# A change to a kernel

A Trainium2 kernel in raw Bass. Each change is traced through the code before it is run; then its result is given, and at the end why.

## The inputs

From the reference program:

~~~python
D_MODEL = 1024
BATCH = 1
SEQ = 256
DEPTH = 2
N_MEM = 256
D_MIX = D_MODEL
HGRN_DK = 128
HGRN_DV = 128
HGRN_WIDTH = D_MIX // 2
HGRN_HEADS = HGRN_WIDTH // HGRN_DV
HGRN_KW = HGRN_HEADS * HGRN_DK
FOX_DH = 64
FOX_WIDTH = D_MIX - HGRN_WIDTH
FOX_HEADS = FOX_WIDTH // FOX_DH
CHUNK = 64
Q_BLOCK = 128
D_FF = 2816
CROSS_HEADS = 4
CROSS_DH = D_MODEL // CROSS_HEADS
EPS = 1e-6
N_IN = 2 * HGRN_KW + 2 * HGRN_WIDTH + 3 * FOX_WIDTH + FOX_HEADS
SB_HEADS = 4
SB_HEAD_DIM = 64
RET_HEADS = 4
RET_QK_DIM = 64
RET_V_DIM = 128
RET_CHUNK = 128
ROPE_BASE = 10000.0
POOL_GROUPS = 4
POOL_GROUP_DIM = 64
POOL_WINDOWS = (2, 4, 8, 16)
N_BRANCHES = 3
SB_W = SB_HEADS * SB_HEAD_DIM
RET_QK_W = RET_HEADS * RET_QK_DIM
RET_V_W = RET_HEADS * RET_V_DIM
POOL_W = POOL_GROUPS * POOL_GROUP_DIM
SPLITS = (SB_W, SB_W, SB_W, RET_QK_W, RET_QK_W, RET_V_W, RET_V_W, POOL_W, N_BRANCHES * D_MODEL)
D_IN = SB_W * 3 + RET_QK_W * 2 + RET_V_W * 2 + POOL_W + N_BRANCHES * D_MODEL
def setup_inputs(seed=0):
    out = dict(first_inputs(seed))
    for name, value in second_inputs(seed + 1).items():
        if name != "x":
            out[name + "_2"] = value
    return out
def setup_inputs(seed=0):
    import zlib
    import numpy as np
    out = dict(_drawn_inputs(seed))
    spreads = {}
    factors = {'cross_norm': 6.251,
     'mem_norm': 3.914,
     'g_ffn1_2': 4.267,
     'pool_scale_2': 21.243,
     'g_ffn2_2': 35.432,
     'g_final_2': 23.091,
     'g_mix_2': 4.209}
    for name, (base, spread) in spreads.items():
        noise = np.random.default_rng([zlib.crc32(name.encode()), seed]).standard_normal(out[name].shape)
        drawn = base * np.exp(spread * noise) if base else spread * noise
        out[name] = __import__('jax').numpy.asarray(drawn.astype(out[name].dtype))
    for name, factor in factors.items():
        out[name] = (out[name] * factor).astype(out[name].dtype)
    return out
~~~

## The kernel

This version passes the check below. Parts that the changes do not touch are left out, as marked.

~~~python
from contextlib import ExitStack
import numpy as np
import concourse.bass as bass
from concourse import mybir
F32 = mybir.dt.float32
F32R = mybir.dt.float32r
I32 = mybir.dt.int32
ALU = mybir.AluOpType
ACT = mybir.ActivationFunctionType
AX = mybir.AxisListType.X
P = 128
SEQ, DM, DFF, DEPTH = 256, 1024, 2816, 2
TB = SEQ // P
# ... lines 14 to 29 left out
A_K = A_IN + 15
A_V = A_K + 4
A_OUT = A_V + 4
# ... lines 33 to 52 left out
X_HEADS, X_D = 8, 64
C_HEADS, C_D = 4, 256
PIECES = 2 * TB
# ... lines 56 to 59 left out
TABLES = (dict(level=128 * len(LEVELS), reset=256, fox_mask=384, ones=256),
          dict(neg_later=128, neg_ones=128, strict=128, cos=64, sin=64, decay=1024, pool=1536))
CONST_AT = {name: (sum(list(t.values())[:n]), cols) for t in TABLES for n, (name, cols) in enumerate(t.items())}
N_CONST = max(sum(t.values()) for t in TABLES)
def constants():
    c = np.zeros((2, P, N_CONST), np.float32)
    def part(name):
        at, cols = CONST_AT[name]
        return c[0 if name in TABLES[0] else 1][:, at:at + cols]
    i = np.arange(P)
    s, t = i[:, None], i[None, :]
    for n, m in enumerate(LEVELS):
# ... lines 72 to 78 stand in the diff
    part("strict")[:] = s < t
    half = 32
    freq = np.float32(10000.0) ** (-np.arange(half, dtype=np.float32) / half)
    ang = np.arange(SEQ, dtype=np.float32)[:, None] * freq[None, :]
    for name, f in (("cos", np.cos), ("sin", np.sin)):
        part(name)[:] = f(ang).reshape(TB, P, half).transpose(1, 0, 2).reshape(P, TB * half)
    for h, head in enumerate(HEAD_ORDER):
        g = np.log(1.0 - 2.0 ** (-5.0 - head))
        for o in range(2):
            d = t + o * P - s
            w = np.where(d >= 0, np.exp(np.maximum(d, 0) * g), 0.0) * 64 ** -0.5
            part("decay")[:, (h * 2 + o) * P:(h * 2 + o + 1) * P] = w
    for n, win in enumerate(POOL_WINDOWS):
        for m, (sb, tb) in enumerate(((0, 0), (0, 1), (1, 1))):
            S, T = s + sb * P, t + tb * P
            count = np.minimum(T + 1, win)
            w = ((S <= T) & (S > T - win)) / count - (S == T)
            part("pool")[:, (n * 3 + m) * P:(n * 3 + m + 1) * P] = w
    return c[0], c[1], np.eye(P, dtype=np.float32)
def build(nc, x, mem, gains, table_a, table_b, eye, lb, out_norm, f_bias, w_pool, pool_scale, W, out):
    with ExitStack() as ctx:
        def sb(name, shape, dt=F32):
            return ctx.enter_context(nc.sbuf_tensor(name, shape, dt))
        def sem(name):
            return ctx.enter_context(nc.semaphore(name))
        raw = sb("raw", [P, RING, 4, 512])
        whi = sb("whi", [P, RING, 4, 512], F32R)
        wlo = sb("wlo", [P, RING, 4, 512], F32R)
        xres = sb("xres", [P, TB, DM])
        xn = sb("xn", [P, TB, DM])
        hT = sb("hT", [P, KT, 2, TB, P], F32R)
        hT_hi, hT_lo = (hT[:, :, v].rearrange("p k t c -> p t k c") for v in range(2))
        gain = sb("gain", [P, DM])
        silu_g = sb("silu_g", [P, TB, 256])
        prod = sb("prod", [P, TB, 256])
        aT_hi = sb("aT_hi", [P, 2, TB, P], F32R)
        aT_lo = sb("aT_lo", [P, 2, TB, P], F32R)
        ident = sb("ident", [P, P])
        cst = sb("cst", [P, N_CONST])
        stat = sb("stat", [P, 2, 3, TB])
        lbt = sb("lbt", [P, DEPTH, H_HEADS])
        lbw = sb("lbw", [P, 3, H_HEADS])
# ... lines 121 to 127 stand in the diff
        fbias = sb("fbias", [8, DEPTH])
        wpool = sb("wpool", [64, DEPTH, 4, 64])
        wpool_l = sb("wpool_l", [64, 4, 64])
        pscale = sb("pscale", [P, DEPTH, 2])
        sst = sb("sst", [P, 5, 16])
        hst = sb("hst", [P, 3, 8])
        arena = sb("arena", [P, 18432])
# ... lines 135 to 141 left out
        (memx_, zf, hq, hk, hv, hg, fq, fk, fv, cum, tmp1, tmp2, lev2, att, attx, fpT, fcs) = take(
            2048, *[1024] * 11, 2048, 1024, 512, 512, 1024)
        memx = memx_.rearrange("p (t d) -> p t d", t=TB)
        fsc, fp = lev2[:, 0:1024], lev2[:, 1024:2048]
# ... lines 146 to 149 left out
        fin = sst[:, 0, :]
        ones_row, busy = prod[0:1, 0, 0:P], lev2[:, 0:P]
        GAIN_BANKS = (1, 3)
        LAST_ORDER = (0, 2, 1, 3)
# ... lines 154 to 160 stand in the diff
        HEAD_BANKS = ((0, 2), (5, 6))
        Q_BANKS = ((4, 5), (1, 3))
        CROSS_TURN = ((1, 3), (4, 7))
        KV_BANKS = ((4, 1), (0, 4), (1, 0), (4, 1))
# ... lines 165 to 168 left out
        ps = ctx.enter_context(nc.psum_tensor("ps", [P, 8, 512], F32))
        ACC, G, TR = 0, 4, 6
# ... lines 171 to 209 left out
        turn_lo = sem("turn_lo")
# ... lines 211 to 220 left out
        sstep = sem("sstep")
        lb_abs, lb_sp = sem("lb_abs"), sem("lb_sp")
        att_zero, h_sp, h_gate, h_sp2 = sem("att_zero"), sem("h_sp"), sem("h_gate"), sem("h_sp2")
        h_key, h_query, h_inv = sem("h_key"), sem("h_query"), sem("h_inv")
# ... lines 225 to 231 stand in the diff
        r_rot, r_turn, r_kT, r_score, r_dec, r_out, r_sq, r_sum, r_rms, r_y, r_yT, r_hi, r_lo = (
            sem(f"r_{n}") for n in ("rot", "turn", "kT", "score", "dec", "out", "sq", "sum", "rms", "y", "yT", "hi", "lo"))
        s_score, s_sp, s_fail, s_after, s_sum, s_exp, s_w, s_out, s_hi, s_lo = (
            sem(f"s_{n}") for n in ("score", "sp", "fail", "after", "sum", "exp", "w", "out", "hi", "lo"))
# ... lines 236 to 272 left out
            def step(ins):
                count[0] += 1
                ins.then_inc(done, 1)
                eng.wait_ge(done, base + count[0])
# ... lines 277 to 279 left out
        def _(sp):
# ... lines 281 to 285 left out
            def cols(a, b_):
                def parts(slot):
                    v = slot.rearrange("p k (t n) -> p k t n", t=2)
                    return [(v[:, :, t, :], src.rearrange("(k p) n -> p k n", p=P)) for t, src in enumerate((a, b_))]
# ... lines 290 to 295 left out
            def ffn(b, l, off, e):
                wg, wu, wd = W[b, e, "gate"], W[b, e, "up"], W[b, e, "down"]
                def gate_up(off, c, step):
                    for k in range(2):
                        if b == l == off == 0:
# ... lines 301 to 304 left out
                            for half in range(2):
                                at = k * 512 + half * 256
                                for t, w in enumerate((wg, wu)):
# ... lines 308 to 324 left out
            for l in range(DEPTH):
                ffn(0, l, A_FFN1, 0)
                w = W["w_in"]
                for n, c0 in enumerate((1536, 512, 0, None, 2048, 2560, 3072, 1024)):
# ... lines 329 to 359 left out
        def _(pool):
            pool.dma_start(ident[:, :], eye).then_inc(ident_loaded, 16)
            for l in range(DEPTH):
# ... lines 363 to 366 left out
                pool.wait_ge(h_cum, l + 1)
# ... lines 368 to 380 left out
                pool.tensor_tensor(o3, o3, hst[:, 2, :].unsqueeze(2).broadcast_to([P, 8, P]), ALU.mult).then_inc(pstep, 1)
                pool.wait_ge(pstep, 2 * l + 1)
                pool.tensor_tensor(o3, o3, onorm_l[:, :].unsqueeze(1).broadcast_to([P, 8, P]), ALU.mult).then_inc(pstep, 1)
# ... lines 384 to 392 left out
        def _(act):
# ... lines 394 to 406 left out
            def squares(src, n, add=None, junk=(sq_junk[:, 0:DM], sq_junk[:, DM:2 * DM])):
                st = stat[:, 1 if add is None else 0]
                for t in range(TB):
                    if add is not None:
                        act.wait_ge(x_ready, PIECES * add + 2 + t + 1)
# ... lines 412 to 414 left out
            def block_squares(n, add, t):
                act.wait_ge(x_ready, PIECES * add + 2 + t + 1)
# ... lines 417 to 449 left out
            def next_gain(b, n, T):
                act.wait_ge(xn_ready, PIECES * (xn_no(b, T) + 1))
                act.dma_start(gain[:, :], gains[n + 1:n + 2, :].broadcast_to([P, DM])).then_inc(gain_loaded, 16)
# ... lines 453 to 458 left out
            def row_out(r, bank=TR):
                act.wait_ge(row_made, r + 1)
                act.activation(rms_row, ps[:, bank, 0:SEQ], ACT.Copy).then_inc(row_ready, 1)
            def ffn(b, l, off, e, T, n, add):
# ... lines 463 to 473 left out
                def up_low(step, u, c=0):
                    wait_unit(act, b, l, u, c)
                    act.wait_ge(act_lo, FF_STEPS * f + step)
                    act.activation(prod[:, :, :], ps[:, G + 2:G + 4, SEQ:2 * SEQ], ACT.Copy).then_inc(up_rest, 1)
# ... lines 478 to 504 left out
                if (b, l, e) == (0, DEPTH - 1, 1):
                    act.wait_ge(xn_ready, PIECES * (T + 1))
                    act.dma_start(final_gain, gains[n + 1:n + 2, :].broadcast_to([P, DM])).then_inc(final_gain_loaded, 16)
                    act.dma_start(gain[:, :], gains[n + 2:n + 3, :].broadcast_to([P, DM])).then_inc(gain_loaded, 16)
# ... lines 509 to 546 left out
            def banks_out(b, l, u, banks, dst):
                wait_unit(act, b, l, u + 1)
                for n, bank in enumerate(banks):
# ... lines 550 to 556 left out
            for l in range(DEPTH):
# ... lines 558 to 591 left out
                for h in range(H_HEADS):
                    apart = act.activation(lev2[:, h * SEQ:(h + 1) * SEQ], tmp2[:, h * SEQ:(h + 1) * SEQ], ACT.Abs, bias=lb_l[:, 2, h:h + 1])
# ... lines 594 to 597 left out
                for h in range(H_HEADS):
                    act.activation(hk[:, h * SEQ:(h + 1) * SEQ], hk[:, h * SEQ:(h + 1) * SEQ], ACT.Exp, scale=-1.0,
# ... lines 600 to 632 left out
                split_hi(0, l, A_K + 3)
                act.wait_ge(h_sum, l + 1)
                act.activation(hst[:, 1, :], hst[:, 0, :], ACT.Sqrt, scale=1.0 / H_D, bias=EPS).then_inc(h_rms, 1)
                def fox_exp(h):
# ... lines 637 to 643 stand in the diff
                    last.then_inc(a_prob, 1)
                def fox_pT(h):
                    act.wait_ge(a_turn, l * X_HEADS + h + 1)
                    if h >= 2:
                        act.wait_ge(a_out, l * X_HEADS + h - 1)
                    act.activation(fp_t[h % 2], ps[:, G + 1, 0:384], ACT.Copy).then_inc(a_pT, 1)
                fox_exp(0)
                fox_exp(1)
                banks_out(0, l, A_K, KV_BANKS[0], zf)
                fox_pT(0)
                fox_exp(2)
                split_hi(0, l, A_V)
                fox_pT(1)
                fox_exp(3)
                split_hi(0, l, A_V + 1)
                fox_pT(2)
                fox_exp(4)
                fox_pT(3)
                fox_exp(5)
                banks_out(0, l, A_K + 2, KV_BANKS[1], hq)
                fox_pT(4)
                fox_exp(6)
                split_hi(0, l, A_V + 2)
                fox_pT(5)
                fox_exp(7)
                fox_pT(6)
                split_hi(0, l, A_V + 3)
                fox_pT(7)
                banks_out(0, l, A_V, KV_BANKS[2], hk)
                split_hi(0, l, A_OUT)
                turn_out(T3, (0, 1))
                split_hi(0, l, A_OUT + 1)
                banks_out(0, l, A_V + 2, KV_BANKS[3], hv)
                turn_out(T3, (2, 3))
                split_hi(0, l, A_OUT + 2)
# ... lines 679 to 690 left out
                def cross_exp(h):
# ... lines 692 to 694 left out
                    for t in range(TB):
                        i, at = 2 * h + t, h % 2 * 512 + t * SEQ
                        last = act.activation(fp[:, at:at + SEQ], ps[:, TR + h % 2, t * SEQ:(t + 1) * SEQ], ACT.Exp,
                                              bias=sst[:, 1, i:i + 1], accum_out=sst[:, 2, i:i + 1])
# ... lines 699 to 721 left out
            for l in range(DEPTH):
# ... lines 723 to 749 left out
                for i, what in enumerate(plan):
# ... lines 751 to 761 left out
                    if i == 3:
                        for t in range(TB):
                            act.wait_ge(r_turn, l * TB + t + 1)
                            act.activation(qk_rT.rearrange("p (k t c) -> p k t c", k=4, t=TB)[:, :, t, :],
                                           ps[:, TR + t, :].rearrange("p (k c) -> p k c", k=4), ACT.Copy).then_inc(r_kT, 1)
# ... lines 767 to 774 left out
                    if i == 9:
# ... lines 776 to 779 left out
                        act.activation(hst[:, 1, :], hst[:, 0, :], ACT.Sqrt, scale=1.0 / P, bias=EPS).then_inc(r_rms, 1)
# ... lines 781 to 795 left out
        def _(pe):
# ... lines 797 to 814 left out
            def turn_piece(b, T, i, banks=(TR, TR + 1)):
                h, t = divmod(i, 2)
                pe.wait_ge(xn_ready, PIECES * xn_no(b, T) + i + 1)
                if h:
                    pe.wait_ge(turn_lo, PIECES * T + i - 1)
# ... lines 820 to 822 left out
            def wait_piece(T, k0, t):
                pe.wait_ge(turn_lo, PIECES * T + k0 // 2 + t + 1)
# ... lines 825 to 863 left out
            def wide_unit(b, l, off, c, k0, first, last, gate_first=False):
# ... lines 865 to 867 left out
                for n0, n1 in ((0, 2), (2, 4)) if gate_first else ((0, 4),):
# ... lines 869 to 873 left out
                    for n, k in tiles:
                        mm = pe.matmul(ps[:, G + n, 0:SEQ], wlo[:, s, k, n * P:(n + 1) * P], both[k][:, 0:SEQ], start=False, stop=last and k == 3,
                                       skip_group_check=True)
# ... lines 877 to 941 left out
            def row(r, n, bank=TR):
                pe.wait_ge(inv_ready, n + 1)
                for t in range(TB):
                    mm = pe.transpose(ps[:, bank, t * P:(t + 1) * P], stat[:, 0, 2, t:t + 1].broadcast_to([P, P]), ident[:, :])
                mm.then_inc(row_made, 1)
            def ffn(b, l, off, e, T, n, T_next=None):
                f = ffn_no(b, l, e)
                r = row_no(b, l, (0, ROWS[b] - 1)[e])
                def turn_act():
                    pe.wait_ge(prod_ready, PRODS * f + TB)
                    for k in range(2):
                        for t in range(TB):
                            mm = pe.transpose(ps[:, ACC + 1, (2 * k + t) * P:(2 * k + t + 1) * P], prod[:, t, k * P:(k + 1) * P], ident[:, :])
                    mm.then_inc(act_turned, 1)
                def down(off, c, step, first, last):
                    lhs = from_hT(4) if last else lambda k: (aT_hi[:, k], aT_lo[:, k])
# ... lines 958 to 989 left out
            for l in range(DEPTH):
                T0, T1, T2, T3, T4, T5, T6 = (turn_no(0, l, j) for j in range(7))
# ... lines 992 to 1020 left out
                def turn_memory():
                    wait_taken(pe, 0, l, 5)
                    for i in (0, 1):
                        turn_piece(0, T2, i, MEM_BANKS[0])
# ... lines 1025 to 1028 left out
                for i, features in enumerate((False, True, True, None, True, True, False, False)):
                    if features is not None:
                        if i == 1:
                            pe.wait_ge(tables_loaded, 32)
                        if i == 5:
                            pe.wait_ge(f_logit, l + 1)
# ... lines 1035 to 1039 left out
                    s = slot_of(0, l, A_GATES)
                    wait_weights(0, l, A_GATES)
                    for k in range(KT):
                        cols = slice(k // 4 * 8, k // 4 * 8 + 8)
# ... lines 1044 to 1064 stand in the diff
                        pe.wait_ge(a_pT, l * X_HEADS + h)
                    for k in range(3):
                        mm = pe.transpose(ps[:, G + 1, k * P:(k + 1) * P], fp[:, h % 2 * 384 + k * P:h % 2 * 384 + (k + 1) * P], ident[:, :])
                    mm.then_inc(a_turn, 1)
                def fox_out(h):
                    pe.wait_ge(a_pT, l * X_HEADS + h + 1)
# ... lines 1071 to 1082 stand in the diff
                        fox_turn(j - 2)
                def hgrn_out():
                    for i in (2, 3):
                        if i == 2:
                            wait_taken(pe, 0, l, 6)
                        turn_piece(0, T2, i, MEM_BANKS[1])
# ... lines 1089 to 1103 left out
                features_unit(0, l, A_K, 0, KV_BANKS[0], True, False, T2, {1: hgrn_out, 3: slot(0)})
                features_unit(0, l, A_K + 1, 4, KV_BANKS[0], False, True, T2, {1: slot(1), 3: slot(2)})
                features_unit(0, l, A_K + 2, 0, KV_BANKS[1], True, False, None, {1: slot(3), 3: slot(4)}, free(7))
                features_unit(0, l, A_K + 3, 4, KV_BANKS[1], False, True, None, {1: slot(5), 3: slot(6)})
                tokens_unit(0, l, A_V, 0, 0, KV_BANKS[2], True, False, then=(slot(7), slot(8)), before_second=free(8))
                tokens_unit(0, l, A_V + 1, 0, 4, KV_BANKS[2], False, True, then=(slot(9), slot(10)))
                tokens_unit(0, l, A_V + 2, 0, 0, KV_BANKS[3], True, False, then=(None, turn_mixed), before_second=free(9))
                tokens_unit(0, l, A_V + 3, 0, 4, KV_BANKS[3], False, True)
                pe.wait_ge(xn_ready, PIECES * (T3 + 1))
                output(0, l, A_OUT, T3, T_next=T4, taken=10)
                def cross_score(h):
# ... lines 1115 to 1119 left out
                    q, k_ = (hg, fq)[h // 2], (zf, hq)[h // 2]
                    for t in range(TB):
                        for k in range(2):
                            at = (2 * (h % 2) + k) * SEQ
                            mm = pe.matmul(ps[:, TR + h % 2, t * SEQ:(t + 1) * SEQ], q[:, at + t * P:at + (t + 1) * P], k_[:, at:at + SEQ],
                                           start=(k == 0), stop=(k == 1))
                    mm.then_inc(c_score, 1)
                def cross_turn(h):
# ... lines 1128 to 1130 left out
                    for n in range(4):
                        mm = pe.transpose(ps[:, G, n * P:(n + 1) * P], fp[:, h % 2 * 512 + n * P:h % 2 * 512 + (n + 1) * P], ident[:, :])
# ... lines 1133 to 1170 left out
            for l in range(DEPTH):
                T0, T1, T2, T3 = (turn_no(1, l, j) for j in range(4))
                ffn(1, l, B_FFN1, 0, T0, norm_no(1, l, 0), T1)
                def rotated_turn():
                    for t in range(TB):
                        pe.wait_ge(r_rot, l * TB + t + 1)
                        for k in range(4):
                            mm = pe.transpose(ps[:, TR + t, k * P:(k + 1) * P], qk_rot[:, t * 512 + k * P:t * 512 + (k + 1) * P], ident[:, :])
# ... lines 1179 to 1274 left out
        def _(dve):
            dve.sem_inc(lo_ready, CREDIT)
            def split_lo(b, l, off, c=0, cols=512):
                s = slot_of(b, l, off)
                dve.wait_ge(hi_ready, unit(b, l, off, c) + 1)
                dve.tensor_tensor(wlo[:, s, :, 0:cols], raw[:, s, :, 0:cols], whi[:, s, :, 0:cols].bitcast(F32),
                                  ALU.subtract).then_inc(lo_ready, 1)
            def first_split_lo(u, half):
                for at in FIRST_PARTS[u, half]:
                    dve.wait_ge(*((hi_ready, u + 1) if at.stop == 4 else (first_hi, FIRST_COUNT[u, at.start])))
                    dve.tensor_tensor(wlo[:, u, at, :], raw[:, u, at, :], whi[:, u, at, :].bitcast(F32),
                                      ALU.subtract).then_inc(lo_ready if at.stop == 4 else first_lo, 1)
# ... lines 1287 to 1303 left out
            def joint_inverse(n):
                dve.wait_ge(sq_sum, 2 * n + 2)
                step(dve.tensor_scalar(stat[:, 0, 0, :], stat[:, 0, 0, :], EPS * DM, None, ALU.add))
                dve.scalar_tensor_tensor(out=stat[:, 1, 0, :], in0=stat[:, 0, 0, :], scalar=EPS, in1=stat[:, 1, 0, :],
                                         op0=ALU.mult, op1=ALU.add).then_inc(both_sums, 1)
# ... lines 1309 to 1317 left out
            def turn_out(T, pieces, banks=(TR, TR + 1)):
                for i in pieces:
# ... lines 1320 to 1322 left out
                    dve.tensor_tensor(at(hT_lo), ps[:, banks[t], :].rearrange("p (k c) -> p k c", k=4), at(hT_hi).bitcast(F32), ALU.subtract).then_inc(turn_lo, 1)
            def add(b, l, j, i, off, factor):
# ... lines 1325 to 1329 left out
                dve.scalar_tensor_tensor(out=piece(xres, i), in0=ps[:, ACC + 2 * t + h, :],
                                         scalar=stat[:, 0, 2, t:t + 1] if factor is None else factor, in1=piece(xres, i),
                                         op0=ALU.mult, op1=ALU.add).then_inc(x_ready, 1)
# ... lines 1333 to 1352 left out
            def ffn(b, l, off, e, T, n):
# ... lines 1354 to 1359 left out
                def first_rest():
                    dve.wait_ge(act_hi, FF_STEPS * f + 1)
                    dve.tensor_tensor(aT_lo[:, :, :, :], ps[:, ACC + 1, :].rearrange("p (k t c) -> p k t c", k=2, t=TB),
                                      aT_hi[:, :, :, :].bitcast(F32), ALU.subtract).then_inc(act_lo, 1)
                def sums(stp, u, c=0, gate_first=False):
# ... lines 1365 to 1368 left out
                    dve.tensor_reduce(silu_g[:, :, :], ps[:, G:G + 2, :].rearrange("p n (v c) -> p n c v", v=2), AX, ALU.add).then_inc(gate_sum, 1)
                    dve.wait_ge(row_ready, row_no(b, l, (0, ROWS[b] - 1)[e]) + 1)
                    dve.wait_ge(gate_sum, WIDE * f + stp)
                    dve.tensor_tensor(silu_g[:, :, :], silu_g[:, :, :], rms_row.unsqueeze(1).broadcast_to([P, 2, SEQ]), ALU.mult).then_inc(gate_scaled, 1)
                    dve.wait_ge(up_rest, WIDE * f + stp)
                    dve.tensor_tensor(prod[:, :, :], ps[:, G + 2:G + 4, 0:SEQ], prod[:, :, :], ALU.add).then_inc(up_sum, 1)
# ... lines 1375 to 1379 left out
                def rest(stp, hi=aT_hi, lo=aT_lo):
                    dve.wait_ge(act_hi, FF_STEPS * f + stp + 1)
                    dve.tensor_tensor(lo[:, :, :, :], prod[:, :, :].rearrange("p k (t c) -> p k t c", t=TB),
                                      hi[:, :, :, :].bitcast(F32), ALU.subtract).then_inc(act_lo, 1)
# ... lines 1384 to 1433 left out
            def last_output(off):
                seen, acc = PIECES * add_no(1, DEPTH, -1), (PIECES - 1) * acc_no(1, DEPTH - 1, ADDS[1] - 1)
                dve.wait_ge(gain_loaded, 16 * norm_no(1, DEPTH, 0))
                for n, i in enumerate(LAST_ORDER):
# ... lines 1438 to 1442 left out
                    dve.scalar_tensor_tensor(out=piece(xres, i), in0=ps[:, ACC + 2 * t + h, :], scalar=stat[:, 0, 2, t:t + 1], in1=piece(xres, i),
                                             op0=ALU.mult, op1=ALU.add).then_inc(x_ready, 1)
                    if n == PIECES - 1:
                        dve.wait_ge(last_sum, 2)
                        dve.tensor_scalar(fin[:, 4:5], fin[:, 2:3], 1.0 / DM, EPS, ALU.mult, ALU.add).then_inc(last_bias, 1)
# ... lines 1448 to 1463 left out
            def head_norm(squares, o, summed, rooted):
                dve.tensor_reduce(hst[:, 0, :], squares.rearrange("p (g c) -> p g c", g=8), AX, ALU.add).then_inc(summed, 1)
                dve.wait_ge(*rooted)
                step(dve.reciprocal(hst[:, 2, :], hst[:, 1, :]))
                o3 = o.rearrange("p (g c) -> p g c", g=8)
                step(dve.tensor_tensor(o3, o3, hst[:, 2, :].unsqueeze(2).broadcast_to([P, 8, P]), ALU.mult))
# ... lines 1470 to 1477 left out
            for l in range(DEPTH):
# ... lines 1479 to 1488 left out
                    scaled_out(0, l, hybrid(i), HYBRID_PAIRS[i], row_no(0, l, 1), [(dst, scale)])
                dve.wait_ge(loaded, N_LOADS * 16)
                dve.wait_ge(tables_loaded, 32)
                dve.memset(ln_lb[:, 0, :], MASKED)
# ... lines 1493 to 1499 stand in the diff
                inverse(norm_no(0, l, 2), 1)
                dve.wait_ge(gain_loaded, 16 * norm_no(0, l, 2) + 16)
                for i in range(PIECES):
                    dve.scalar_tensor_tensor(out=piece(xn, i), in0=piece(memx, i), scalar=stat[:, 1, 2, i % 2:i % 2 + 1],
# ... lines 1504 to 1508 left out
                dve.scalar_tensor_tensor(out=ln_lb[:, 1, :], in0=lbw[:, 0, :], scalar=0.0, in1=lbw[:, 1, :], op0=ALU.min, op1=ALU.subtract)
                step(dve.scalar_tensor_tensor(out=lbw[:, 2, :], in0=lbw[:, 0, :], scalar=0.0, in1=lbw[:, 1, :], op0=ALU.max, op1=ALU.add))
# ... lines 1511 to 1514 left out
                dve.tensor_tensor(lb_l[:, 2, :], lb_l[:, 1, :], lb_l[:, 0, :], ALU.subtract)
                dve.wait_ge(h_sp, l + 1)
                dve.scalar_tensor_tensor(out=hk, in0=zf, scalar=0.0, in1=tmp1, op0=ALU.max, op1=ALU.add)
                dve.scalar_tensor_tensor(out=tmp2, in0=zf, scalar=0.0, in1=tmp1, op0=ALU.min, op1=ALU.subtract).then_inc(h_gate, 1)
                dve.wait_ge(h_gate, l + 1)
                def head(m, h):
                    return m[:, h * SEQ:(h + 1) * SEQ]
                for h in range(H_HEADS):
                    last = dve.tensor_scalar(head(zf, h), head(tmp2, h), lb_l[:, 1, h:h + 1], lb_l[:, 0, h:h + 1], ALU.add, ALU.max)
# ... lines 1524 to 1529 left out
                dve.tensor_tensor(fcs_f, ps[0:8, TR, 0:SEQ], rms_row[0:8, :], ALU.mult).then_inc(f_logit, 1)
                dve.wait_ge(f_logit, l + 1)
                step(dve.tensor_scalar(fcs_f, fcs_f, fbias[:, l:l + 1], None, ALU.add))
# ... lines 1533 to 1535 left out
                step(dve.tensor_tensor(zf, zf, lev2[:, 0:1024], ALU.add))
                for h in range(H_HEADS):
                    last = dve.tensor_tensor_scan(head(cum, h), con("reset"), head(zf, h), 0.0, ALU.mult, ALU.add)
                last.then_inc(h_cum, 1)
# ... lines 1540 to 1546 left out
                def keep(n):
                    bank = ACC + 2 * (n % 2)
                    if n == 0:
                        dve.wait_ge(att_zero, l + 1)
                        dve.copy_predicated(att.rearrange("p (g c) -> p g c", c=P),
                                            ident[:, :].bitcast(I32).unsqueeze(1).broadcast_to([P, 8, P]),
# ... lines 1553 to 1556 left out
                    dve.copy_predicated(att.rearrange("p (g b c) -> p g b c", g=8, c=2 * m)[:, :, :, m:2 * m],
                                        con("level", (n - 1) * P, P).bitcast(I32).rearrange("p (b c) -> p b c", c=2 * m)[:, :, m:2 * m].unsqueeze(1).broadcast_to([P, 8, B, m]),
                                        ps[:, bank:bank + 2, :].rearrange("p a (g b c) -> p (a g) b c", g=4, c=2 * m)[:, :, :, m:2 * m]).then_inc(lev_kept, 1)
                split_lo(0, l, U + 10)
                projected(4, fq, X_D ** -0.5)
# ... lines 1562 to 1573 stand in the diff
                held = {0: U + 12, 1: U + 13, 3: U + 14, 5: A_K}
                for n in range(NL):
                    decayed(n)
                    if n + 1 < NL:
# ... lines 1578 to 1581 left out
                    if n == 1:
                        projected(5, fk)
# ... lines 1584 to 1595 left out
                dve.tensor_reduce(hst[:, 0, :], tmp1.rearrange("p (g c) -> p g c", g=8), AX, ALU.add).then_inc(h_sum, 1)
                split_lo(0, l, A_K + 3)
                def fox_max(h):
                    at = h % 2 * 384
                    dve.wait_ge(a_score, l * X_HEADS + h + 1)
                    if h >= 2:
# ... lines 1602 to 1622 stand in the diff
                step(dve.reciprocal(sst[:, 4, :], sst[:, 2, :]))
                dve.wait_ge(xn_ready, PIECES * T3 + 2)
                for t in range(TB):
                    dve.tensor_tensor(xn[:, t, 512:1024].rearrange("p (h d) -> p h d", h=X_HEADS),
                                      ps[:, ACC + 2 + t, :].rearrange("p (h d) -> p h d", h=X_HEADS),
                                      sst[:, 4, :].rearrange("p (h t) -> p t h", t=TB)[:, t, :].unsqueeze(2).broadcast_to([P, X_HEADS, X_D]),
# ... lines 1629 to 1643 left out
                def queries(i, dst):
                    wait_unit(dve, 0, l, A_Q + 2 * i + 1)
                    dve.wait_ge(row_ready, row_no(0, l, 2) + 1)
                    for n, bank in enumerate(Q_BANKS[i]):
                        last = dve.scalar_tensor_tensor(
                            out=dst[:, n * 512:(n + 1) * 512].rearrange("p (f c) -> p f c", c=SEQ), in0=ps[:, bank, :].rearrange("p (f c) -> p f c", c=SEQ),
                            scalar=C_D ** -0.5, in1=rms_row.unsqueeze(1).broadcast_to([P, 2, SEQ]), op0=ALU.mult, op1=ALU.mult)
                    last.then_inc(feat_out, 1)
                def cross_max(h):
                    dve.wait_ge(c_score, l * C_HEADS + h + 1)
                    step(dve.tensor_reduce(sst[:, 0, 2 * h:2 * h + 2], ps[:, TR + h % 2, :].rearrange("p (t c) -> p t c", t=TB), AX, ALU.max))
                    dve.tensor_scalar(sst[:, 1, 2 * h:2 * h + 2], sst[:, 0, 2 * h:2 * h + 2], -1.0, None, ALU.mult).then_inc(c_max, 1)
                def heads_out(half):
                    dve.wait_ge(c_out, l * C_HEADS + 2 * half + 2)
                    step(dve.reciprocal(sst[:, 4, 4 * half:4 * half + 4], sst[:, 2, 4 * half:4 * half + 4]))
                    for t in range(TB):
                        dve.tensor_tensor(piece(xn, 2 * half + t).rearrange("p (h d) -> p h d", d=C_D),
                                          ps[:, HEAD_BANKS[half][t], :].rearrange("p (h d) -> p h d", d=C_D),
                                          sst[:, 4, 4 * half:4 * half + 4].rearrange("p (h t) -> p t h", t=TB)[:, t, :].unsqueeze(2).broadcast_to([P, 2, C_D]),
# ... lines 1663 to 1668 left out
                queries(1, fq)
# ... lines 1670 to 1682 left out
            for l in range(DEPTH):
# ... lines 1684 to 1697 left out
                for t, tmp in enumerate((st1, st3)):
                    xx = qk_r[:, t * 512:(t + 1) * 512].rearrange("p (h d) -> p h d", h=8)
                    x1, x2 = xx[:, :, 0:32], xx[:, :, 32:64]
                    cos, sin = (con(n, t * 32, 32).unsqueeze(1).broadcast_to([P, 8, 32]) for n in ("cos", "sin"))
# ... lines 1702 to 1706 left out
                for t, q in enumerate(parts):
                    rot = qk_rot[:, t * 512:(t + 1) * 512].rearrange("p (h d) -> p h d", h=8)
                    dve.tensor_tensor(rot[:, :, 0:32], q[0], q[1], ALU.subtract)
                    dve.tensor_tensor(rot[:, :, 32:64], q[2], q[3], ALU.add).then_inc(r_rot, 1)
# ... lines 1711 to 1718 left out
                dve.scalar_tensor_tensor(out=st2, in0=zs, scalar=0.0, in1=st1, op0=ALU.min, op1=ALU.subtract)
                step(dve.scalar_tensor_tensor(out=st3, in0=zs, scalar=0.0, in1=st1, op0=ALU.max, op1=ALU.add))
# ... lines 1721 to 1736 left out
                dve.tensor_tensor(st2, st2, ps[:, 0:3, :].rearrange("p a c -> p (a c)"), ALU.add).then_inc(s_sum, 1)
# ... lines 1738 to 1747 left out
                dve.tensor_tensor(hT_lo[:, :, 0:2, :].rearrange("p t k c -> p k t c"), ps[:, 3, :].rearrange("p (k t c) -> p k t c", k=2, t=TB),
                                  hT_hi[:, :, 0:2, :].rearrange("p t k c -> p k t c").bitcast(F32), ALU.subtract).then_inc(s_lo, 1)
                for t in range(TB):
                    dve.wait_ge(r_hi, l * TB + t + 1)
                    dve.tensor_tensor(hT_lo[:, t, 2:6, :], ps[:, G + t, :].rearrange("p (k c) -> p k c", k=4),
                                      hT_hi[:, t, 2:6, :].bitcast(F32), ALU.subtract).then_inc(r_lo, 1)
# ... lines 1754 to 1780 left out
                for i in range(PIECES):
# ... lines 1782 to 1790 left out
                    dve.tensor_tensor(piece(xn, i), piece(xn, i), piece(br_tmp.rearrange("p (t d) -> p t d", t=TB), i), ALU.add).then_inc(xn_ready, 1)
# ... lines 1792 to 1810 left out
    for names, last in zip(NORM_ORDER, ("final_norm", "g_final_2")):
# ... lines 1812 to 1832 left out
~~~

## The check

Each version is built for the chip and then run in the instruction-level simulator with its race detector on. The run must end, and the outputs must be finite and agree with the reference within bounds. A version can fail by a data race, a semaphore race, a deadlock, NaN or inf, wrong values, a read of memory that it has not written, or a refusal by the build. The simulator fills memory that was never written with NaN and refuses most reads of bytes that still belong to an earlier tile.

## Change 1, to the kernel above

~~~diff
--- before.py
+++ after.py
@@ -72,7 +72,7 @@
         part("level")[:, n * P:(n + 1) * P] = (s // (2 * m) == t // (2 * m)) & (s % (2 * m) < m) & (t % (2 * m) >= m)
     part("reset")[:] = (np.arange(SEQ) % P != 0)[None, :]
     causal = np.where(t <= s, 0.0, MASKED)
-    part("fox_mask")[:] = np.concatenate([causal, np.zeros((P, P)), causal], 1)
+    part("fox_mask")[:] = np.concatenate([np.zeros((P, P)), causal, causal], 1)
     part("ones")[:] = 1.0
     part("neg_later")[:] = -(s > t).astype(np.float32)
     part("neg_ones")[:] = -1.0
@@ -121,7 +121,7 @@
         lb_l = sb("lb_l", [P, 3, H_HEADS])
         onorm_l = sb("onorm_l", [P, H_D])
         pscale_l = sb("pscale_l", [P, 2])
-        head_row = sb("head_row", [8, 8], F32R)
+        head_row = sb("head_row", [P, 8], F32R)
         ln_lb = sb("ln_lb", [P, DEPTH, H_HEADS])
         ln_1mlb = sb("ln_1mlb", [P, DEPTH, H_HEADS])
         onorm = sb("onorm", [P, DEPTH, H_D])
@@ -154,7 +154,9 @@
         FIRST_PARTS = {(0, 0): (slice(0, 2),), (0, 1): (slice(2, 3), slice(3, 4)), (1, 0): (slice(0, 2),), (1, 1): (slice(2, 4),)}
         FIRST_COUNT = {(0, 0): 1, (0, 2): 2, (1, 0): 3}
         fcs_f, fcs_c, fcs_t = (fcs[0:8, a:a + 256] for a in (0, 256, 768))
-        gate_hi, gate_lo = (m[0:8, :, :, :].rearrange("p k t c -> p (k t c)")[:, 0:384] for m in (aT_hi, aT_lo))
+        gate = aT_hi[:, :, :, :].rearrange("p k t c -> p (k t c)")[:, 0:SEQ]
+        GATE_HI, GATE_LO = ((slice(a, a + 8), slice(a + 64, a + 72)) for a in (0, 32))
+        FOX_AT = ((0, SEQ, P), (1, 0, SEQ))
         fp_t = (fpT[:, 0:384], attx[:, 0:384])
         MEM_BANKS = ((4, 5), (6, 7))
         cp_t = (att[:, 0:512], att[:, 512:1024])
@@ -225,7 +227,7 @@
         lev_diff, lev_exp, lev_ready, lev_prod, lev_kept = (sem(f"lev_{n}") for n in ("diff", "exp", "ready", "prod", "kept"))
         h_out, h_sq, h_sum, h_rms = sem("h_out"), sem("h_sq"), sem("h_sum"), sem("h_rms")
         f_abs, f_sp, f_cum = (sem(f"f_{n}") for n in ("abs", "sp", "cum"))
-        f_logit, h_cum = sem("f_logit"), sem("h_cum")
+        f_logit, f_heads, h_cum = sem("f_logit"), sem("f_heads"), sem("h_cum")
         a_score, a_masked, a_max, a_prob, a_turn, a_pT, a_out = (
             sem(f"a_{n}") for n in ("score", "masked", "max", "prob", "turn", "pT", "out"))
         c_score, c_max, c_prob, c_turn, c_pT, c_out = (sem(f"c_{n}") for n in ("score", "max", "prob", "turn", "pT", "out"))
@@ -637,7 +639,7 @@
                     act.wait_ge(a_max, l * X_HEADS + h + 1)
                     if h >= 2:
                         act.wait_ge(a_turn, l * X_HEADS + h - 1)
-                    for t, a, w in ((0, 0, P), (1, P, 2 * P)):
+                    for t, a, w in FOX_AT:
                         i, at = 2 * h + t, h % 2 * 384 + a
                         last = act.activation(fp[:, at:at + w], fsc[:, at:at + w], ACT.Exp,
                                               bias=sst[:, 1, i:i + 1], accum_out=sst[:, 2, i:i + 1])
@@ -1044,21 +1046,22 @@
                         mm = split_product(ps[0:8, TR, 0:SEQ].rearrange("p (t c) -> p t c", t=TB), whi[:, s, k % 4, cols], wlo[:, s, k % 4, cols],
                                            hT_hi[:, :, k, :], hT_lo[:, :, k, :], k == 0, k == KT - 1)
                     mm.then_inc(unit_done, 1)
-                def fox_score(h):
-                    r, j, o = h % 2 * 64, h // 2, ps[:, TR + h % 2, 0:384]
-                    if h == 0:
+                def fox_scores(p):
+                    if p == 0:
                         pe.wait_ge(f_cum, l + 1)
                         wait_taken(pe, 0, l, 4)
-                    if h < 2:
-                        pe.wait_ge(turn_lo, PIECES * T2 + 3 + h)
+                        pe.wait_ge(turn_lo, PIECES * T2 + 4)
                     else:
-                        pe.wait_ge(a_masked, l * X_HEADS + h - 1)
-                    q, k = fq[r:r + 64, j * SEQ:(j + 1) * SEQ], fk[r:r + 64, j * SEQ:(j + 1) * SEQ]
-                    sel = head_row[:, h:h + 1].broadcast_to([8, P])
-                    pe.matmul(o, sel, gate_hi, start=True, stop=False, skip_group_check=True)
-                    pe.matmul(o, sel, gate_lo, start=False, stop=False, skip_group_check=True)
-                    pe.matmul(o[:, 0:P], q[:, 0:P], k[:, 0:P], start=False, stop=True, skip_group_check=True)
-                    pe.matmul(o[:, P:384], q[:, P:SEQ], k, start=False, stop=True, skip_group_check=True).then_inc(a_score, 1)
+                        pe.wait_ge(a_masked, l * X_HEADS + 2 * p)
+                    heads = [(ps[:, TR + n, :], slice(64 * n, 64 * n + 64)) for n in range(2)]
+                    at = slice(p * SEQ, (p + 1) * SEQ)
+                    for n, (o, r) in enumerate(heads):
+                        pe.matmul(o.rearrange("p (t c) -> p t c", t=TB), head_row[r, 2 * p + n:2 * p + n + 1].broadcast_to([64, P]),
+                                  gate[r].unsqueeze(1).broadcast_to([64, TB, SEQ]), start=True, stop=False, skip_group_check=True)
+                    for o, r in heads:
+                        pe.matmul(o[:, 0:SEQ], fq[r, at][:, P:SEQ], fk[r, at], start=False, stop=True, skip_group_check=True)
+                    for o, r in heads:
+                        pe.matmul(o[:, SEQ:384], fq[r, at][:, 0:P], fk[r, at][:, 0:P], start=False, stop=True, skip_group_check=True).then_inc(a_score, 1)
                 def fox_turn(h):
                     pe.wait_ge(a_prob, l * X_HEADS + h + 1)
                     if h:
@@ -1071,12 +1074,12 @@
                     v = [fv[:, t * 512 + h * 64:t * 512 + (h + 1) * 64] for t in range(TB)]
                     o = [ps[:, ACC + 2 + t, h * 64:(h + 1) * 64] for t in range(TB)]
                     p = [fp_t[h % 2][:, n * P:(n + 1) * P] for n in range(3)]
-                    pe.matmul(o[0], p[0], v[0], start=True, stop=True)
-                    pe.matmul(o[1], p[1], v[0], start=True, stop=False)
-                    pe.matmul(o[1], p[2], v[1], start=False, stop=True).then_inc(a_out, 1)
+                    pe.matmul(o[0], p[2], v[0], start=True, stop=True)
+                    pe.matmul(o[1], p[0], v[0], start=True, stop=False)
+                    pe.matmul(o[1], p[1], v[1], start=False, stop=True).then_inc(a_out, 1)
                 def fox(j):
-                    if j < X_HEADS:
-                        fox_score(j)
+                    if j < X_HEADS and j % 2 == 0:
+                        fox_scores(j // 2)
                     if j >= 3:
                         fox_out(j - 3)
                     if 2 <= j < X_HEADS + 2:
@@ -1493,7 +1496,9 @@
                 dve.memset(ln_1mlb[:, 0, :], 0.0)
                 if l == 0:
                     dve.wait_ge(ident_loaded, 16)
-                    dve.tensor_copy(head_row[:, :], ident[0:8, 0:8])
+                    dve.tensor_reduce(hst[:, 0, :], ident[:, :].rearrange("p (b c) -> p c b", b=4)[:, 0:8, :], AX, ALU.add).then_inc(f_heads, 1)
+                    dve.wait_ge(f_heads, 1)
+                    dve.tensor_copy(head_row[:, :], hst[:, 0, :])
                 step(dve.tensor_tensor(lbw[:, 0, :], lbt[:, 1, :], lbt[:, 0, :], ALU.subtract))
                 absolute(lbw[:, 1, :], lbw[:, 0, :]).then_inc(lb_abs, 1)
                 split_lo(0, l, U + 4)
@@ -1562,12 +1567,11 @@
                 dve.wait_ge(f_sp, l + 1)
                 step(dve.scalar_tensor_tensor(out=fcs_f, in0=fcs_f, scalar=0.0, in1=fcs_t, op0=ALU.min, op1=ALU.subtract))
                 step(dve.tensor_tensor_scan(fcs_c, con("ones", rows=8), fcs_f, 0.0, ALU.mult, ALU.add))
-                blocks = ((slice(0, P), fcs_c[:, 0:P]), (slice(P, 384), fcs_c))
-                for at, c in blocks:
-                    last = dve.tensor_scalar(gate_hi[:, at], c, -1.0, None, ALU.mult)
+                for at in GATE_HI:
+                    last = dve.tensor_scalar(gate[at], fcs_c, -1.0, None, ALU.mult)
                 step(last)
-                for at, c in blocks:
-                    last = dve.scalar_tensor_tensor(out=gate_lo[:, at], in0=c, scalar=-1.0, in1=gate_hi[:, at].bitcast(F32), op0=ALU.mult, op1=ALU.subtract)
+                for at in GATE_LO:
+                    last = dve.scalar_tensor_tensor(out=gate[at], in0=fcs_c, scalar=-1.0, in1=gate[GATE_HI[0]].bitcast(F32), op0=ALU.mult, op1=ALU.subtract)
                 last.then_inc(f_cum, 1)
                 split_lo(0, l, U + 11)
                 dve.wait_ge(h_key, H_HEADS * (l + 1))
@@ -1602,21 +1606,22 @@
                         dve.wait_ge(a_prob, l * X_HEADS + h - 1)
                     dve.tensor_tensor(fsc[:, at:at + 384], ps[:, TR + h % 2, 0:384], con("fox_mask"), ALU.add).then_inc(a_masked, 1)
                     dve.wait_ge(a_masked, l * X_HEADS + h + 1)
-                    dve.tensor_reduce(sst[:, 0, 2 * h:2 * h + 1], fsc[:, at:at + P], AX, ALU.max)
-                    step(dve.tensor_reduce(sst[:, 0, 2 * h + 1:2 * h + 2], fsc[:, at + P:at + 384], AX, ALU.max))
+                    for t, a, w in FOX_AT:
+                        last = dve.tensor_reduce(sst[:, 0, 2 * h + t:2 * h + t + 1], fsc[:, at + a:at + a + w], AX, ALU.max)
+                    step(last)
                     dve.tensor_scalar(sst[:, 1, 2 * h:2 * h + 2], sst[:, 0, 2 * h:2 * h + 2], -1.0, None, ALU.mult).then_inc(a_max, 1)
                 fox_max(0)
                 dve.wait_ge(h_rms, l + 1)
                 dve.reciprocal(hst[:, 2, :], hst[:, 1, :]).then_inc(h_inv, 1)
                 fox_max(1)
+                split_lo(0, l, A_V)
                 fox_max(2)
-                split_lo(0, l, A_V)
                 fox_max(3)
                 split_lo(0, l, A_V + 1)
                 fox_max(4)
                 fox_max(5)
+                split_lo(0, l, A_V + 2)
                 fox_max(6)
-                split_lo(0, l, A_V + 2)
                 fox_max(7)
                 split_lo(0, l, A_V + 3)
                 dve.wait_ge(a_out, X_HEADS * (l + 1))
~~~

### Trace

1. The diff, in order.
- `fox_mask`: blocks become zeros, causal, causal.
- `head_row`: [8, 8] becomes [P, 8].
- `gate_hi`/`gate_lo` become one view `gate` of `aT_hi`, with row slices `GATE_HI`, `GATE_LO` and the table `FOX_AT`.
- New semaphore `f_heads`.
- `fox_exp`: loop over `FOX_AT`.
- `fox_score(h)` becomes `fox_scores(p)`: banks 6 and 7, `a_score`, `a_masked`, `turn_lo`.
- `fox_out`: indices of `p` permuted.
- `fox(j)`: scores only at even j.
- `head_row` built through `hst[:, 0, :]`.
- Gate writes go to rows 0, 64 (hi) and 32, 96 (lo).
- `fox_max`: reduces over `FOX_AT`.
- The DVE sequence moves `split_lo(0, l, A_V)` before `fox_max(2)` and `split_lo(0, l, A_V + 2)` before `fox_max(6)`.

2. Layout. The first matmul writes 512 columns, keys 0..255 twice. `o[:, 0:SEQ]` then adds query block 1 against all keys, and `o[:, SEQ:384]` adds query block 0 against keys 0..127. The mask is zeros on 0..127 (block 1, early keys), causal on 128..255 and causal on 256..383. `FOX_AT` gives t=0 offset 256 width 128, and t=1 offset 0 width 256. In `fox_out`, `p[2]` is block 0, and `p[0]`, `p[1]` are block 1 against `v[0]`, `v[1]`. All four agree, and columns 384..511 are never read.

3. Does `head_row` select the right rows? `ident` as "p (b c) -> p c b", b=4, c=32, cut to 8, is [P, 8, 4]. Its sum over b is 1 exactly where p % 32 == c. For h=3, r=0:64 selects rows 3 (hi) and 35 (lo); r=64:128 selects 67 and 99. Rows 8..31 of each quadrant carry zero weight. Under them lies old `aT_hi` data. `rest` and `first_rest` read `aT_hi[:, :, :, :]` over all partitions in the preceding ffn, so those rows hold ffn activations. Zero times finite adds nothing.

4. Who writes `hst[:, 0, :]` before `tensor_copy` reads it? The reduce does, with `f_heads` and `wait_ge(f_heads, 1)` between. It runs at l == 0 only, so the constant 1 is right. The later `h_sum` reduce overwrites it on the same engine.

5. Gate writes. `tensor_scalar` goes to rows 0:8 and 64:72, `step(last)` follows, then the lo writes read `gate[0:8]` and `fcs_c`. Both inputs begin in quadrant 0, so the Trainium skill's VectorE rule on two SBUF inputs starting in different quadrants is not triggered. Only the output changes quadrant. `last.then_inc(f_cum, 1)` covers the earlier writes on DVE's in-order stream.

6. Do the concurrent row tiles share a bank? Rows 0:64 always write bank 6 and rows 64:128 always write bank 7. The Trainium skill's PSUM page bars different row tiles from one bank at a time, and these pairs keep apart.

7. Counts. Each pair adds 2 to `a_score`; the increment for n=0 sits on head 2p's last matmul. Head 0 waits for 1, head 1 for 2, head 7 for 8, in layer 0. For p=1 the wait is `a_masked` >= 2 (heads 0 and 1 read out), and for p=3 it is >= 6. `turn_lo` >= PIECES * T2 + 4 frees banks 6 and 7 from pieces 2 and 3 of `MEM_BANKS[1]`. The printed DVE and ACT sequences after `fox_max(0)` and `fox_exp(0)` contain only T3 turns, so nothing there makes that wait circular.

8. Does the moved split still meet its wait? `split_lo` contains `dve.wait_ge(hi_ready, unit(b, l, off, c) + 1)`. For A_V the matching producer on ACT is `split_hi(0, l, A_V)`. Its ACT order is unchanged by the diff:
`fox_exp(0)`, `fox_exp(1)`, `banks_out(0, l, A_K, ...)`, `fox_pT(0)`, `fox_exp(2)`, `split_hi(0, l, A_V)`.

9. ACT at `fox_exp(2)`, l = 0: `act.wait_ge(a_max, l * X_HEADS + h + 1)` needs `a_max` >= 3. `a_max` rises by one at the end of each `fox_max`. The new DVE order is `fox_max(0)`, reciprocal, `fox_max(1)`, `split_lo(0, l, A_V)`, `fox_max(2)`. When DVE reaches the split, `a_max` is 2. DVE waits for `hi_ready` of A_V. ACT cannot issue that split until `a_max` is 3, and the third increment stands behind DVE's wait. That is a cycle of two in-order streams.

10. Could another increment release `hi_ready`? The body of `split_hi` is left out. The printed ACT sequence has `split_hi(0, l, A_K + 3)` before the fox part and A_V next, so the count stands at A_V's own index, one short of `unit(...) + 1`. The printed `CREDIT` is added to `lo_ready`, not to `hi_ready`. Before the change DVE ran `fox_max(2)` first, so `a_max` reached 3 and ACT got through.

11. The second move has the same shape: `split_lo(0, l, A_V + 2)` now precedes `fox_max(6)`, while ACT issues `split_hi(0, l, A_V + 2)` after `fox_exp(6)`, which needs `a_max` >= 7 with only 6 supplied. By contrast `split_lo(A_V + 1)` follows `fox_max(3)`, as `split_hi(A_V + 1)` follows `fox_exp(3)`, and it is in order.

12. Weighing. The layout, the selector, the gate rows, the banks and the score counts close. The moved `split_lo` does not: in layer 0, on any schedule, DVE waits for ACT's A_V split and ACT waits for DVE's third `a_max`. No output would be reached before that. The forecast is a hang.

Verdict before the run: it deadlocks (chance of passing: 3 in 100).

### Result

The version deadlocked.

~~~text
DeadlockException: Deadlock detected!
simulate(): machine quiescent with 50 timeline(s) still parked — deadlock:
  core 0 I-11759: parked on SemWait { wait: SyncWait { sync_type: semaphore, id: 130, ant_name: Some("hi_ready"), wait_mode: sem_ge_imm, wait_value: Some(53), wait_reg: None }, receive_overhead_ns: 7 }
  core 0 I-1231: parked on SemWait { wait: SyncWait { sync_type: semaphore, id: 185, ant_name: Some("a_max"), wait_mode: sem_ge_imm, wait_value: Some(3), wait_reg: None }, receive_overhead_ns: 4 }
  core 0 I-176: parked on SemWait { wait: SyncWait { sync_type: semaphore, id: 131, ant_name: Some("lo_ready"), wait_mode: sem_ge_imm, wait_value: Some(56), wait_reg: None }, receive_overhead_ns: 0 }
  core 0 I-4108: parked on SemWait { wait: SyncWait { sync_type: semaphore, id: 184, ant_name: Some("a_masked"), wait_mode: sem_ge_imm, wait_value: Some(4), wait_reg: None }, receive_overhead_ns: 29 }
[cut]
~~~

## Trying a fix

Steps 9 and 10 found this fault: DVE's `hi_ready` wait for 53 in `split_lo(0, l, A_V)` and ACT's `a_max` wait for 3 in `fox_exp(2)` each hold the other's producer. Step 11 names its twin. The repair puts both splits back behind `fox_max(2)` and `fox_max(6)`. The message is cut.

~~~diff
--- before.py
+++ after.py
@@ -1615,12 +1615,12 @@
                 dve.reciprocal(hst[:, 2, :], hst[:, 1, :]).then_inc(h_inv, 1)
                 fox_max(1)
+                fox_max(2)
                 split_lo(0, l, A_V)
-                fox_max(2)
                 fox_max(3)
                 split_lo(0, l, A_V + 1)
                 fox_max(4)
                 fox_max(5)
+                fox_max(6)
                 split_lo(0, l, A_V + 2)
-                fox_max(6)
                 fox_max(7)
                 split_lo(0, l, A_V + 3)
~~~

`fox_max(2)` and `fox_max(6)` now supply `a_max` 3 and 7 before DVE waits for the matching split. PE's pair waits, `a_masked` >= 4 and 6, need `fox_max(3)` and `fox_max(5)`, whose preceding splits depend only on earlier slots in the printed code. The chief risk is a race or wrong value in the new selector, gate rows or score layout, which the hang hid; these closed when traced, so passing is likely. Chance of passing: 87 in 100.

The patched version passed the check.

The run confirms that the two swaps suffice in the simulator; the patched version was not run on a chip. They cure the fault and keep the paired scores, giving up the earlier place of both splits. The second swap was not tested alone. The forecast's "depend only on earlier slots in the printed code" claims too much: the bodies of `split_hi` and `slot` are left out, so that part was a guess.

## Why change 1 failed

The deciding rule comes from the code: two in-order streams must not each hold back the increment the other awaits. The Trainium skill's page on debugging hangs lists an unsatisfiable set of semaphore waits among their causes, and its PSUM page calls the ScalarE and VectorE queues strict FIFO, so a chip would hang too. Before the change, `fox_max(2)` and `fox_max(6)` stood ahead of these splits.

The trace in hindsight. The verdict before the run was right, and its cause is the reported one. Step 9 decided it.

Step 3 is false in "For h=3, r=0:64 selects rows 3 (hi) and 35 (lo)": head 3 is n=1 of pair p=1, so it uses only r=64:128, rows 67 and 99.

Step 10 rested on the left-out body of `split_hi`; the parked `hi_ready` wait settles that no other increment came. Step 3 also leaned on left-out writers of `aT_hi`; the pass of the patched version bears out its result that the added rows do no harm in the simulator.

Step 11 named a second cycle. No run reached it, and the patched version lacks it: there `split_lo(0, l, A_V + 2)` follows `fox_max(6)`.

To carry over. When a change moves a waiting step earlier in one engine's stream, find its producer in the other engine's order and check that nothing ahead of that producer waits, directly or through another engine, for an increment now placed after the moved step.
